# A change to a kernel

A Trainium2 kernel in raw Bass. Each change is traced through the code before it is run; then its result is given, and at the end why.

## The inputs

From the reference program:

~~~python
D_MODEL = 1024
BATCH = 1
SEQ = 256
DEPTH = 1
CHUNK = 64
PLE_DIM = 256
HEAD_DIM = 64
SWA_HEADS = 8
SWA_KV_HEADS = 2
SWA_GROUP = SWA_HEADS // SWA_KV_HEADS
WINDOW = 128
SWA_BLOCK = WINDOW
FOX_HEADS = 8
FOX_BLOCK = 128
D_FF = 4 * D_MODEL
N_BRANCH = 2
RMS_EPS = 1e-6
SWA_Q = SWA_HEADS * HEAD_DIM
SWA_KV = SWA_KV_HEADS * HEAD_DIM
FOX_W = FOX_HEADS * HEAD_DIM
GATE_W = N_BRANCH * D_MODEL
SPLIT_POINTS = tuple(np.cumsum([SWA_Q, SWA_KV, SWA_KV, FOX_W, FOX_W, FOX_W, FOX_HEADS]).tolist())
D_IN = SPLIT_POINTS[-1] + GATE_W
N_HEADS_A = 8
HEAD_DIM_A = 64
ROT_DIM = HEAD_DIM_A // 4
ROPE_THETA = 500000.0
N_HEADS_IDX = 8
HEAD_DIM_IDX = 64
TOPK_MAX = 256
Q_BLOCK = 128
N_HEADS_R = 4
HEAD_DIM_RK = 128
HEAD_DIM_RV = 256
RET_CHUNK = 128
RET_THETA = 10000.0
D_FF_2 = 2816
NORM_EPS = 1e-6
NEG = -1e30
D_IN_2 = sum(SPLIT_SIZES)
_drawn_inputs = setup_inputs
def setup_inputs(seed=0):
    out = dict(first_inputs(seed))
    for name, value in second_inputs(seed + 1).items():
        if name != "x":
            out[name + "_2"] = value
    return out
def setup_inputs(seed=0):
    import zlib
    import numpy as np
    out = dict(_drawn_inputs(seed))
    spreads = {}
    factors = {'g_mix': 6.805,
     'swa_sinks': 8.0,
     'g_mlp': 3.138,
     'g_ple': 132.809,
     'g_final': 2.716,
     'b_ada_2': 4.975,
     'norm1_w_2': 8.0,
     'gn_w_2': 8.0,
     'norm2_w_2': 8.0,
     'final_norm_w_2': 24.104}
    for name, (base, spread) in spreads.items():
        noise = np.random.default_rng([zlib.crc32(name.encode()), seed]).standard_normal(out[name].shape)
        drawn = base * np.exp(spread * noise) if base else spread * noise
        out[name] = __import__('jax').numpy.asarray(drawn.astype(out[name].dtype))
    for name, factor in factors.items():
        out[name] = (out[name] * factor).astype(out[name].dtype)
    return out
~~~

## The kernel

This version passes the check below. Parts that the changes do not touch are left out, as marked.

~~~python
from contextlib import ExitStack
import numpy as np
import concourse.bass as bass
from concourse import mybir
P = 128
F32 = mybir.dt.float32
F32R = mybir.dt.float32r
BF16 = mybir.dt.bfloat16
ALU = mybir.AluOpType
ACT = mybir.ActivationFunctionType
AX = mybir.AxisListType
SEQ = 256
TILES = SEQ // P
D = 1024
KT = D // P
HD = 64
HEADS = 8
EPS = 1e-6
# ... lines 19 to 76 left out
SIGNALS = {
# ... lines 78 to 84 left out
    "hi_done": "ACT: units' upper halves", "lo_done": "DVE: units' lower halves, the raw slot is free",
# ... lines 86 to 89 left out
    "wt_done": "PE: banks transposed", "wt_hi": "ACT: their upper halves", "wt_lo": "DVE: their lower halves, the bank is free",
    "affine": "DVE: modulated contraction tiles", "affine_lo": "DVE: lower halves of modulated pairs",
    "squares": "ACT: sums of squares", "ms_done": "DVE: mean squares", "rstd_done": "Pool: rstd", "rows_left": "DVE: a tile's left half times its root", "rows_right": "ACT: its right half",
    "half_done": "DVE: rstd / 2", "nr8_done": "DVE: -rstd / 8", "h_done": "DVE: quarters of the residual",
# ... lines 94 to 97 left out
    "cum_done": "PE: cumulative sums", "cum_hi": "ACT: their upper halves", "cum_lo": "DVE: their lower halves",
    "scores_done": "PE: minus scores", "rmin_done": "DVE: row minima", "exp_done": "ACT: exponentials", "probs_done": "DVE: probabilities",
    "pt_done": "PE: probabilities transposed", "pt_copied": "ACT: their copy", "pv_done": "PE: heads' outputs",
    "aT_hi": "ACT: pairs of heads, upper halves", "aT_lo": "DVE: pairs of heads, lower halves",
    "index_done": "PE: index heads' products", "index_relu": "ACT: their relu", "index_sum": "DVE: heads added", "selected": "DVE: mask of the selected keys",
    "kq_done": "PE: keys by queries", "decayed": "DVE: times the decay", "av_done": "PE: heads' outputs", "gvar": "DVE: variance + eps",
    "grstd": "Pool: rstd of the group norm", "gshift": "DVE: -mean * rstd", "og_done": "ACT: normed heads", "y_gated": "DVE: gated heads' tiles",
    "gr_done": "DVE: silu gates' tiles", "gn_half": "DVE: group norm's weight / 2",
    "gated": "DVE: branches times their gates", "mixed_done": "DVE: merged halves' tiles",
    "hid_minor": "ACT: copies of the minor products of hidden units", "hid_sums": "DVE: hidden units out of their banks", "relu": "ACT: relu tiles", "squared": "ACT: squared tiles", "first_bank": "PE: first of the two banks of a chunk of hidden units", "hid_hi": "ACT: upper halves",
    "hid_lo": "DVE: lower halves", "pT_done": "PE: p transposed", "pT_hi": "ACT: upper half", "pT_lo": "DVE: lower half",
# ... lines 109 to 113 left out
    "ffn_minor": "ACT: copies of the minor products of a chunk's gate and up part", "ffn_sums": "DVE: a chunk's gate (odd counts) and up part (even) out of their banks", "ffn_tanh": "ACT: tanh(gate / 2)", "ffn_silu": "DVE: twice silu", "ffn_hid": "DVE: twice the hidden units",     "ffn_hi": "ACT: upper halves", "ffn_lo": "DVE: lower halves", "ffn_out": "PE: the output's banks", "out_gated": "DVE: units of w_out times the gate's columns",
# ... lines 115 to 119 left out
    def add(self, loads, slot=None):
# ... lines 121 to 132 left out
def build(nc, x, p, g_mix, w_in, b_forget, swa_sinks, w_br_swa, w_br_fox, w_mix_out, g_mlp, w_ff1, w_ff2,
# ... lines 134 to 149 left out
        for half in range(2):
# ... lines 151 to 153 left out
    for half, kp in SQUARE:
# ... lines 155 to 172 left out
    for half in range(2):
# ... lines 174 to 181 left out
    for half in range(2):
# ... lines 183 to 185 left out
    for half in range(2):
# ... lines 187 to 189 left out
    for half, kp in SQUARE:
        st.add([(0, 512, pair(w_out_2, kp, 512 * half, 512))])
    U_FN = len(st.slot)
    FN_CHUNKS = D_FF_2 // 256
    def fn_slot():
        return (len(st.slot) - U_FN) % FFN_RAW
    for j in range(FN_CHUNKS + 1):
# ... lines 197 to 200 left out
        if j:
            for kk in range(2):
                src = wide(w_ffn_down_2, 2 * (j - 1) + kk)
                st.add([(0, 512, src)] if j < FN_CHUNKS else [(d, 256, src[:, :, d:d + 256]) for d in (0, 256)], fn_slot())
    U_END = len(st.slot)
    U_FNL = U_FN + 4
    U_FNE = U_END - 2
    for u in range(U_FN, U_FN + FFN_RAW):
        assert st.previous(u) <= u - FFN_RAW
    assert U_FFL % RAW == 0 and 12 % SPLIT == 0
    with ExitStack() as ctx:
        def sb(name, shape, dt=F32):
            return ctx.enter_context(nc.sbuf_tensor(name, shape, dt))
        sems = {name: ctx.enter_context(nc.semaphore(name)) for name in SIGNALS}
        def sem(name):
            return sems[name]
# ... lines 217 to 223 left out
        h = sb("h", [P, TILES, D])
        nat = sb("nat", [P, 2, TILES, 512])
# ... lines 226 to 229 left out
        halves = sb("halves", [P, 32])
# ... lines 231 to 236 left out
        gate_b = sb("gate_b", [P, 2, D])
# ... lines 238 to 248 left out
        rstd = sm(14).rearrange("p (k t) -> p k t", t=2)
        ms = sm(14).rearrange("p (k t) -> p k t", t=2)
        sq = sm(28).rearrange("p (k i t) -> p k i t", i=2, t=2)
# ... lines 252 to 296 left out
        gates = z(9472, TILES, 2, D)
        ada_acc = z(0, 6 * D)
        ada_raw = z(6 * D, 4, 1536)
        p_sb = z(6 * D + 6144, TILES, SEQ)
        pg = z(8 * D, TILES, D)
        g_row = z(12800, D)
        pp0 = z(6 * D, 512)
        ada_rows = z(6 * D + 512, 512)
        gate_rows = z(6 * D + 1024, 512)
# ... lines 306 to 315 left out
        vr = z(11136, TILES, D)
        gr = z(13184, TILES, D)
# ... lines 318 to 320 left out
        grow2 = z(10752, D)
# ... lines 322 to 333 left out
        def _(sp):
            def load(u):
# ... lines 336 to 338 left out
                for d, n, src in st.loads[u]:
                    sp.dma_start(raw[:, st.slot[u], :, d:d + n], src).then_inc(landed[st.slot[u]], 16)
# ... lines 341 to 358 left out
            with sp.Fori(1, FF_CHUNKS) as j:
                for r in range(8):
                    sp.wait_ge(lo_done, j * 8 + (U_FFL + r - RAW - 7))
                    if r < 4:
                        src = ff1.rearrange("(k p) n -> p k n", p=P)[:, 2 * r:2 * r + 2, bass.ds(j * 512, 512)]
                    else:
                        src = ff2.rearrange("(k p) (h n) -> p k h n", p=P, n=512)[:, bass.ds(j * 4 + (r - 8), 1), :, :].rearrange("p k h n -> p (k h) n")
                    sp.dma_start(raw[:, st.slot[U_FFL + r], :, :], src).then_inc(landed[st.slot[U_FFL + r]], 16)
            for u in range(U_FFE, U_FNL):
                load(u)
            with sp.Fori(0, (FN_CHUNKS - 1) // 2) as i:
                for q in range(12):
# ... lines 371 to 373 left out
                    if e < 4:
                        for d, w in ((0, w_ffn_gate_2), (256, w_ffn_up_2)):
                            src = w.rearrange("(k p) n -> p k n", p=P)[:, 2 * e:2 * e + 2, bass.ds(i * 512 + 256 * j0, 256)]
                            sp.dma_start(raw[:, st.slot[u], :, d:d + 256], src).then_inc(landed[st.slot[u]], 16)
                    else:
                        src = w_ffn_down_2.rearrange("(k p) (h n) -> p k h n", p=P, n=512)[
                            :, bass.ds(i * 4 + (2 * (j0 - 1) + e - 4), 1), :, :].rearrange("p k h n -> p (k h) n")
                        sp.dma_start(raw[:, st.slot[u], :, :], src).then_inc(landed[st.slot[u]], 16)
# ... lines 382 to 390 left out
        def _(pool):
            roots = [0]
            def root(k, n=1, t0=0, t1=TILES):
                roots[0] += 1
                pool.wait_ge(sem("ms_done"), roots[0])
                nc.gpsimd.tensor_tensor(rstd[:, k:k + n, t0:t1], ms[:, k:k + n, t0:t1], neg_half[:, :, t0:t1][:, 0:n], ALU.pow)\
# ... lines 397 to 408 left out
            for i, v in enumerate((2, 5)):
                pool.dma_start(gate_b[0:1, i, :], b_ada_2[None, v * D:(v + 1) * D]).then_inc(sem("gate_bias_in"), 16)
# ... lines 411 to 423 left out
            for i, v in enumerate((2, 5)):
                part = ada_acc[0:1, v * D:(v + 1) * D]
# ... lines 426 to 454 left out
        def _(act):
            done = [0]
            def split_hi(u, n, landed_at, used_at):
                if U_WO <= u < U_FN:
# ... lines 459 to 464 left out
            def split_to(u_last):
                for u in range(done[0], u_last + 1):
                    split_hi(u, spans(u), st.landed[u], u - SPLIT + 1 if u >= SPLIT else None)
                done[0] = max(done[0], u_last + 1)
            wt = [0]
            def wide_hi(banks, dst, kt0, scale=None, bias=None):
                for i, b in enumerate(banks):
                    act.wait_ge(sem("wt_done"), wt[0] + 1)
                    for kk in range(2):
                        kt = kt0 + 2 * i + kk
                        src = B[:, b, kk * SEQ:(kk + 1) * SEQ]
# ... lines 476 to 478 left out
                        elif bias is None:
                            last = nc.scalar.activation(dst[:, kt, :], src, ACT.Copy, scale=vec[:, scale + kt:scale + kt + 1])
                        else:
                            last = nc.scalar.activation(dst[:, kt, :], src, ACT.Identity, scale=scale[:, kt:kt + 1], bias=bias[:, kt:kt + 1])
# ... lines 483 to 485 left out
            def squares(k, half, ready, count, src=None, tiles=range(TILES)):
                src = h if src is None else src
                for t in tiles:
                    if ready is not None:
                        act.wait_ge(ready, count + t)
                    if squared_so_far[0]:
                        act.wait_ge(sem("squares"), squared_so_far[0])
                    nc.scalar.activation(junk[:, :], src[:, t, 512 * half:512 * half + 512], ACT.Square, scale=D ** -0.5,
                                         accum_out=sq[:, k, half, t:t + 1]).then_inc(sem("squares"), 1)
                    squared_so_far[0] += 1
# ... lines 496 to 511 left out
            def to_nat(k, t, src, scale, dst=None):
                return nc.scalar.activation(nat[:, k % 2, t, 0:512] if dst is None else dst, src, ACT.Copy, scale=scale)
# ... lines 514 to 537 left out
            squares(0, 0, None, 0)
            split_to(5)
            squares(0, 1, None, 0)
            split_to(AHEAD + 3)
            act.wait_ge(sem("nr8_done"), 1)
            for c in range(5):
# ... lines 544 to 549 left out
                for t in range(TILES):
                    bank = B[:, 2 * (c % 2) + t, :]
                    r = rstd[:, 0, t:t + 1]
                    if c == 1:
                        for dup in range(2):
                            to_nat(1, t, bank[:, 0:P].rearrange("p (g d) -> p g d", g=2), r,
                                   nat[:, 1, t, 0:2 * P].rearrange("p (g u d) -> p g u d", g=2, u=2)[:, :, dup, :])
# ... lines 557 to 604 left out
            for half in range(2):
                squares(1, half, sem("h_done"), 2 * half + 1)
            split_to(U_FF + 1 + AHEAD)
            def hidden_minor(j_done, chunks):
                for b in range(2):
# ... lines 610 to 613 left out
                    nc.scalar.activation(nat[:, 0, b, :].rearrange("p (k n) -> p k n", k=2), B[:, 2 * b:2 * b + 2, SEQ:2 * SEQ], ACT.Copy)\
                        .then_inc(sem("hid_minor"), 1)
            def relu2(count):
                for b in range(2):
                    act.wait_ge(sem("hid_sums"), count - 1 + b)
                    nc.scalar.activation(nat[:, 0, b, :], nat[:, 0, b, :], ACT.Relu).then_inc(sem("relu"), 1)
            def square(count):
                for b in range(2):
                    act.wait_ge(sem("relu"), count - 1 + b)
                    nc.scalar.activation(nat[:, 1, b, :], nat[:, 0, b, :], ACT.Square).then_inc(sem("squared"), 1)
            def hidden_hi(b, count):
                act.wait_ge(sem("squared"), count)
                nc.scalar.activation(xT_hi[:, 2 * b:2 * b + 2, :], nat[:, 1, b, :].rearrange("p (k n) -> p k n", k=2),
                                     ACT.Copy).then_inc(sem("hid_hi"), 1)
            split_to(U_FF + 3 + AHEAD)
            for b in range(2):
# ... lines 630 to 633 left out
                nc.scalar.activation(nat[:, 0, b, :], B[:, 2 + b, :], ACT.Relu).then_inc(sem("relu"), 1)
# ... lines 635 to 665 left out
            def ple_gate(half, t):
                nc.scalar.activation(pg[:, t, 512 * half:512 * half + 512], B[:, 4 + 2 * half + t, :], ACT.Tanh,
                                     scale=half_rstd[:, 1, t:t + 1]).then_inc(sem("pg_exp"), 1)
            def root_rows(k, t, src):
                act.wait_ge(sem("rstd_done"), {4: 4, 5: 6}[k] + t)
                nc.scalar.activation(nat[:, t, 1, :], src[:, t, 512:D], ACT.Copy, scale=rstd[:, k, t:t + 1]).then_inc(sem("rows_right"), 1)
            def ple_squares(half, t, which=(0, 1)):
                if 0 in which:
                    squares(3, half, sem("h_done"), 9 + 2 * half, tiles=(t,))
                if 1 in which:
                    squares(4, half, sem("hg_done"), 1 + 2 * half, pg, tiles=(t,))
            split_to(U_PG + 3)
            for half in range(2):
                squares(2, half, sem("h_done"), 2 * half + 5)
# ... lines 680 to 689 left out
            ple_squares(0, 1, (0,))
            act.wait_ge(sem("last_first_tile"), 2)
            ple_gate(1, 0)
            split_to(U_IN2)
            ple_squares(1, 0)
            split_to(U_IN2 + 1)
            ple_squares(0, 1, (1,))
            root_rows(4, 0, pg)
            act.wait_ge(units_used, U_PG + 8)
            ple_gate(1, 1)
            modulated = [0]
            def modulate(bank, kt0, a, b, buf, pairs=(0, 1)):
                if 0 in pairs:
                    act.wait_ge(sem("wt_done"), wt[0] + 1)
                    wt[0] += 1
                    modulated[0] += 1
                    if modulated[0] > 3:
                        act.wait_ge(sem("affine_lo"), 2 * (modulated[0] - 3))
                v = buf[:, (modulated[0] - 1) % 3, :]
                for pair in pairs:
                    for kk in (2 * pair, 2 * pair + 1):
                        k = kt0 + kk
                        m = nc.scalar.activation(v[:, kk * P:(kk + 1) * P], B[:, bank, kk * P:(kk + 1) * P], ACT.Identity,
                                                 scale=a[:, k:k + 1], bias=b[:, k:k + 1])
                    m.then_inc(sem("affine"), 1)
            act.wait_ge(sem("mod_1"), 1)
            modulate(1, 0, gate_a1, ada_col[:, 0:8], temp)
# ... lines 717 to 723 stand in the diff
            for q in range(60):
                u = U_IN2 + q
                split_to(u + AHEAD)
                c = q // 4
                if q == 1:
                    act.wait_ge(sem("gate_sum"), 1)
                    nc.scalar.activation(gate_rows, B[:, 4, :], ACT.Copy).then_inc(sem("gate_rows_out"), 1)
                if q % 4 == 3:
                    act.wait_ge(units_used, u + 1)
                    if c in (2, 3, 5, 6):
                        act.wait_ge(sem("natT_bank"), {2: 9, 3: 10, 5: 12, 6: 14}[c])
                    for t in range(TILES):
                        bank = B[:, 2 * (c % 2) + t, :]
                        if c == 0:
                            to_nat(0, t, bank[:, 0:SEQ], HD ** -0.5, nat[:, 0, t, SEQ:2 * SEQ])
                            for dup in range(2):
                                to_nat(1, t, bank[:, SEQ:SEQ + HD], 1.0, nat[:, 1, t, dup * HD:(dup + 1) * HD])
                            last = to_nat(1, t, bank[:, SEQ + HD:SEQ + HD + 8], HEADS ** -0.5, iw[:, t, :])
                        elif c == 1:
                            last = to_nat(0, t, bank[:, 0:SEQ], HD ** -0.5, nat[:, 0, t, 0:SEQ])
                        elif c in (2, 3, 5, 6):
                            last = to_nat({2: 0, 3: 1, 5: 0, 6: 1}[c], t, bank, -HD ** -0.5 if c == 2 else 1.0)
                        elif c == 4:
                            act.wait_ge(sem("pads_zero"), 7)
                            last = to_nat(0, t, bank.rearrange("p (h d) -> p h d", d=HD), 1.0, values(vs_pad)[:, t, :, :])
                        elif c in (7, 8):
                            last = to_nat(0, t, bank, 1.0, vr[:, t, 512 * (c - 7):512 * (c - 6)])
# ... lines 751 to 757 left out
                if 13 <= q < 21:
                    i = q - 13
                    act.wait_ge(sem("index_done"), i + 1)
                    if i >= 2:
                        act.wait_ge(sem("index_sum"), i - 1)
                    nc.scalar.activation(prob[:, i % 2, :], B[:, 4 + i % 2, 0:KEYS], ACT.Relu).then_inc(sem("index_relu"), 1)
                if 35 <= q < 43:
                    head_pt(q - 19)
                if 33 <= q < 41:
                    head_exp(q - 17, False)
                if q in (37, 39, 41, 43):
                    head_out_hi((q - 37) // 2 + 8, (q - 37) // 2)
                if q >= 47 and (q - 47) % 3 == 0 and (q - 47) // 3 < R_HEADS:
                    i = (q - 47) // 3
                    act.wait_ge(sem("gshift"), i + 1)
                    if i >= 2:
                        act.wait_ge(sem("y_gated"), 2 * i - 2)
                    for t in range(TILES):
                        last = nc.scalar.activation(nat[:, i % 2, t, 0:R_DV], B[:, 6 + i % 2, t * R_DV:(t + 1) * R_DV], ACT.Identity,
                                                    scale=grstd[:, i, t:t + 1], bias=gshift[:, i, t:t + 1])
                    last.then_inc(sem("og_done"), 1)
            wide_hi((4, 5), xT_hi, 0, V_GN)
            wide_hi((6, 7), xT_hi, 4, V_GN)
            split_to(U_WO)
            wide_hi((2, 3), sT_hi, 0)
            split_to(U_WO + 1 + AHEAD)
            wide_hi((0, 1), sT_hi, 4)
# ... lines 785 to 798 stand in the diff
            modulate(7, 4, gate_a2, ada_col[:, 16:24], temp2)
            def ffn_hi(par, count):
                act.wait_ge(sem("ffn_hid"), count)
                nc.scalar.activation(sT_hi[:, 2 * par:2 * par + 2, :], ffn_hid[:, par, :].rearrange("p (k n) -> p k n", k=2),
                                     ACT.Copy).then_inc(sem("ffn_hi"), 1)
            def ffn_minor(par, count, used):
                act.wait_ge(sem("first_bank"), count)
                for i, v in enumerate((ffn_gate, ffn_hid)):
                    if i:
                        act.wait_ge(units_used, used)
                    nc.scalar.activation(v[:, par, :].rearrange("p (k n) -> p k n", k=2), B[:, 2 * i:2 * i + 2, SEQ:2 * SEQ], ACT.Copy)\
                        .then_inc(sem("ffn_minor"), 1)
            def ffn_tanh(par, sums):
                act.wait_ge(sem("ffn_sums"), sums)
                nc.scalar.activation(ffn_act[:, par, :], ffn_gate[:, par, :], ACT.Tanh, scale=0.5).then_inc(sem("ffn_tanh"), 1)
            split_to(U_FN + 3 + FFN_AHEAD)
            ffn_minor(0, FF_CHUNKS + 1, U_FN + 4)
            ffn_tanh(0, 1)
            ffn_hi(0, 1)
            with act.Fori(0, (FN_CHUNKS - 1) // 2) as i:
                def ffn_split(q):
                    u = U_FNL + q
                    per = 64 if len(st.loads[u]) == 2 else 32
                    act.wait_ge(landed[st.slot[u]], i * per + st.landed[u])
                    act.wait_ge(units_used, i * 12 + (u - SPLIT + 1))
                    nc.scalar.activation(w_hi[:, u % SPLIT, :, :], raw[:, st.slot[u], :, :], ACT.Copy).then_inc(hi_done, 1)
                for half in range(2):
# ... lines 826 to 834 left out
            for t in range(TILES):
                for half in range(2):
                    squares(6, half, sem("h_done"), 17 + t + half, tiles=(t,))
        @block.vector
        def _(dve):
            done = [0]
            chain = [0]
            def link(ins):
                chain[0] += 1
                ins.then_inc(sem("dve_chain"), 1)
                dve.wait_ge(sem("dve_chain"), chain[0])
            def split_to(u_last):
                for u in range(done[0], u_last + 1):
                    dve.wait_ge(hi_done, u + 1)
                    n = spans(u)
                    nc.vector.tensor_tensor(w_lo[:, u % SPLIT, :, 0:n], raw[:, st.slot[u], :, 0:n],
                                            w_hi[:, u % SPLIT, :, 0:n].bitcast(F32), ALU.subtract).then_inc(lo_done, 1)
                done[0] = max(done[0], u_last + 1)
# ... lines 853 to 867 left out
            def mean_square_of(k, t, count):
                dve.wait_ge(sem("squares"), count)
                nc.vector.scalar_tensor_tensor(ms[:, k, t:t + 1], sq[:, k, 0, t:t + 1], EPS, sq[:, k, 1, t:t + 1], ALU.add,
                                               ALU.add).then_inc(sem("ms_done"), 1)
            def mean_square(k, count):
                dve.wait_ge(sem("squares"), count)
                return nc.vector.scalar_tensor_tensor(ms[:, k, :], sq[:, k, 0, :], EPS, sq[:, k, 1, :], ALU.add, ALU.add)
# ... lines 875 to 905 left out
            def head_norm(n, swa):
                dve.wait_ge(sem("exp_done"), n + 1)
                if swa:
                    link(nc.vector.tensor_tensor(psum_e[:, n, :], psum_e[:, n, :], esink[:, n, :], ALU.add))
                link(nc.vector.reciprocal(rden[:, n, :], psum_e[:, n, :]))
# ... lines 911 to 920 left out
            nc.vector.memset(halves[:, :], 0.5)
# ... lines 922 to 945 left out
            mean_square(0, 4).then_inc(sem("ms_done"), 1)
            dve.wait_ge(sem("rstd_done"), 1)
            nc.vector.tensor_scalar(half_rstd[:, 0, :], rstd[:, 0, :], 0.5, None, ALU.mult).then_inc(sem("half_done"), 1)
            nc.vector.tensor_scalar(nr8, rstd[:, 0, :], -HD ** -0.5, None, ALU.mult).then_inc(sem("nr8_done"), 1)
# ... lines 950 to 1001 left out
            def merge(half, count):
                for t in range(TILES):
                    dve.wait_ge(sem("gated"), count + t + 1)
                    nc.vector.tensor_tensor(nat[:, half, t, :], gates[:, t, 0, 512 * half:512 * half + 512],
                                            gates[:, t, 1, 512 * half:512 * half + 512], ALU.add).then_inc(sem("mixed_done"), 1)
            def add_h(t, half, bank, factor=1.0):
                v = h[:, t, 512 * half:512 * half + 512]
                nc.vector.scalar_tensor_tensor(v, B[:, bank, :], factor, v, ALU.mult, ALU.add).then_inc(sem("h_done"), 1)
# ... lines 1010 to 1038 left out
            link(nc.vector.tensor_scalar(ctmp, ctmp, 0.5, 0.5, ALU.mult, ALU.add))
            link(nc.vector.tensor_tensor(silu_c, ctmp, vec[:, V_C:V_C + 8], ALU.mult))
# ... lines 1041 to 1048 left out
            mean_square(1, 8).then_inc(sem("ms_done"), 1)
# ... lines 1050 to 1053 left out
            def hidden_lo(i, count):
                    dve.wait_ge(sem("hid_hi"), count)
                    nc.vector.tensor_tensor(xT_lo[:, 2 * i:2 * i + 2, :], nat[:, 1, i, :].rearrange("p (k n) -> p k n", k=2),
                                            xT_hi[:, 2 * i:2 * i + 2, :].bitcast(F32), ALU.subtract).then_inc(sem("hid_lo"), 1)
            def hidden_sums(count):
                for b in range(2):
                    v = nat[:, 0, b, :].rearrange("p (k n) -> p k n", k=2)
# ... lines 1061 to 1090 left out
            link(nc.vector.tensor_tensor(rstd2, rstd[:, 1, :], rstd[:, 1, :], ALU.mult))
# ... lines 1092 to 1097 left out
            split_to(U_PG + 2)
            wide_lo((6, 7), sT_hi, sT_lo, 4, V_GPLE)
            def add_ple(half, tiles):
                for t in tiles:
                    v = pg[:, t, 512 * half:512 * half + 512]
                    dve.wait_ge(sem("pg_exp"), 2 * half + t + 1)
                    link(nc.vector.scalar_tensor_tensor(v, v, 1.0, B[:, 2 * t + half, :] if t or half else pp0, ALU.add, ALU.mult))
                    hv = h[:, t, 512 * half:512 * half + 512]
                    nc.vector.scalar_tensor_tensor(hv, v, 0.5, hv, ALU.mult, ALU.add).then_inc(sem("h_done"), 1)
                    dve.wait_ge(sem("h_done"), 9 + 2 * half + t)
                    nc.vector.tensor_tensor(v, hv, g_row[:, 512 * half:512 * half + 512], ALU.mult).then_inc(sem("hg_done"), 1)
            dve.wait_ge(sem("g_row_in"), 16)
            split_to(U_PG + 3)
            mean_square(2, 12).then_inc(sem("ms_done"), 1)
            split_to(U_PG + 4)
            dve.wait_ge(sem("rstd_done"), 3)
            nc.vector.tensor_scalar(half_rstd[:, 1, :], rstd[:, 2, :], 0.5, None, ALU.mult).then_inc(sem("half_done"), 1)
            split_to(U_PG + 5)
            split_to(U_PG + 6)
            add_ple(0, (0,))
            split_to(U_PG + 7)
            add_ple(0, (1,))
            add_ple(1, (0,))
            split_to(U_IN2)
            def ple_mean_squares(t):
                dve.wait_ge(sem("squares"), 17 + 3 * t)
                one = slice(t, t + 1)
# ... lines 1125 to 1133 stand in the diff
                    modulated[0] += 1
                i = modulated[0] - 1
                rows = slice(t * P, (t + 1) * P)
                v = buf[:, i % 3, :].rearrange("p (k n) -> p k n", k=4)
                for pair in pairs:
                    k = kt0 + 2 * pair
                    dve.wait_ge(sem("affine"), 2 * i + pair + 1)
                    link(nc.vector.tensor_copy(xT_hi[:, k:k + 2, rows], v[:, 2 * pair:2 * pair + 2, :]))
                    nc.vector.tensor_tensor(xT_lo[:, k:k + 2, rows], v[:, 2 * pair:2 * pair + 2, :], xT_hi[:, k:k + 2, rows].bitcast(F32),
                                            ALU.subtract).then_inc(sem("affine_lo"), 1)
            ple_mean_squares(0)
            dve.wait_ge(sem("ada_cols"), 1)
            for i, v in enumerate((0, 3)):
                link(nc.vector.tensor_tensor(ada_col[:, 16 * i:16 * i + 16], B[:, 0, 16 * i:16 * i + 16],
                                             vec[:, V_BADA + 8 * v:V_BADA + 8 * v + 16], ALU.add))
                nc.vector.scalar_tensor_tensor((gate_a1, gate_a2)[i], ada_col[:, 16 * i + 8:16 * i + 16], 1.0,
                                               vec[:, (V_NORM1, V_NORM2)[i]:(V_NORM1, V_NORM2)[i] + 8], ALU.add, ALU.mult)\
                    .then_inc(sem(f"mod_{i + 1}"), 1)
            root_rows(4, 4, 0, pg)
            nc.vector.tensor_scalar(vec[:, V_GN:V_GN + 8], vec[:, V_GN:V_GN + 8], 0.5, None, ALU.mult).then_inc(sem("gn_half"), 1)
            split_to(U_IN2 + 1)
            add_ple(1, (1,))
# ... lines 1156 to 1162 stand in the diff
            split_modulated(1, 0, temp)
            split_modulated(1, 4, temp)
            split_to(U_IN2 + 5)
            for t in range(TILES):
                nc.vector.tensor_scalar(h[:, t, :], pg[:, t, :], rstd[:, 3, t:t + 1], None, ALU.mult).then_inc(sem("y_ready"), 1)
            def rotate(x1, x2, cos, sin, shape):
                n = int(np.prod(shape))
                names = dict(zip("abc", shape))
                v = [temp[:, i, 0:n].rearrange("p (a b c) -> p a b c", **names) for i in range(3)]
                nc.vector.tensor_tensor(v[0], x1, cos, ALU.mult)
                nc.vector.tensor_tensor(v[1], x2, sin, ALU.mult)
                link(nc.vector.tensor_tensor(v[2], x1, sin, ALU.mult))
                nc.vector.tensor_tensor(x1, v[0], v[1], ALU.subtract)
                link(nc.vector.tensor_tensor(x2, x2, cos, ALU.mult))
                nc.vector.tensor_tensor(x2, v[2], x2, ALU.add).then_inc(sem("roped"), 1)
            def rope(k, heads):
                v = nat[:, k % 2, :, 0:heads * HD].rearrange("p t (h d) -> p t h d", d=HD)
                tab = [cst[:, c:c + 16].rearrange("p (t d) -> p t d", t=2)[:, :, None, :].to_broadcast([P, 2, heads, 8]) for c in (C_COS_A, C_SIN_A)]
                rotate(v[:, :, :, 0:8], v[:, :, :, 8:16], *tab, (2, heads, 8))
            def rope_full(k):
                v = nat[:, k % 2, :, :].rearrange("p t (h d) -> p t h d", d=R_DK)
                tab = [cst[:, c:c + P].rearrange("p (t d) -> p t d", t=2)[:, :, None, :].to_broadcast([P, 2, R_HEADS, 64]) for c in (C_COS_R, C_SIN_R)]
                rotate(v[:, :, :, 0:64], v[:, :, :, 64:128], *tab, (2, R_HEADS, 64))
            TOP_ROUNDS = (21, 22, 23, 25, 26, 27, 29, 30)
            ROPE = {8: ((4, HEADS), (5, 2)), 12: ((6, HEADS),), 16: ((7, HEADS),)}
            COPY = {11: (4, iqT, (6, 7), 2), 16: (6, qsT, (6, 7), 2), 28: (8, qrT, (6, 7), 2), 32: (9, krT, (6, 7), 2)}
            COPY_HALVES = {12: (5, ik_pad, (6,), 1, 5), 20: (7, ks_pad, (6, 7), 2, 6)}
            for q in range(60):
# ... lines 1191 to 1212 left out
                if 13 <= q < 21:
                    i = q - 13
                    if i == 0:
                        link(nc.vector.tensor_scalar(score, causal, -1.0, 0.0, ALU.mult, ALU.add))
# ... lines 1217 to 1223 left out
                if q in TOP_ROUNDS:
# ... lines 1225 to 1227 left out
                    src = work if i else score
                    for t, (k0, k1) in enumerate(TILE_KEYS):
                        last = nc.vector.max(top8[:, t, :], src[:, k0:k1])
                    link(last)
                    for t, (k0, k1) in enumerate(TILE_KEYS):
                        last = nc.vector.match_replace(work[:, k0:k1], top8[:, t, :], src[:, k0:k1], TAKEN)
                    link(last)
                if q == 31:
                    link(nc.vector.tensor_scalar(work, work, TAKEN / 2, BIG, ALU.is_gt, ALU.mult))
# ... lines 1237 to 1251 left out
                if q >= 46 and (q - 46) % 3 == 0 and (q - 46) // 3 < R_HEADS:
# ... lines 1253 to 1256 left out
                    link(last)
                    for t in range(TILES):
                        last = nc.vector.bn_aggr(mv[:, i, t, :], bns[:, i, t, :])
                    link(last)
                    nc.vector.tensor_scalar(gvar[:, i, :], mv[:, i, :, 1], EPS, None, ALU.add).then_inc(sem("gvar"), 1)
# ... lines 1262 to 1266 left out
                if q >= 48 and (q - 48) % 3 == 0 and (q - 48) // 3 < R_HEADS:
                    i = (q - 48) // 3
                    dve.wait_ge(sem("og_done"), i + 1)
                    for t in range(TILES):
                        v = gr[:, t, i * R_DV:(i + 1) * R_DV]
                        nc.vector.tensor_tensor(v, nat[:, i % 2, t, 0:R_DV], v, ALU.mult).then_inc(sem("y_gated"), 1)
# ... lines 1273 to 1278 left out
            def merge2(half, count):
                for t in range(TILES):
                    dve.wait_ge(sem("gated"), count + t + 1)
                    nc.vector.tensor_tensor(nat[:, half, t, :], gates2[0, half][:, t, :], gates2[1, half][:, t, :], ALU.add)\
                        .then_inc(sem("mixed_done"), 1)
            def add_gated(t, half, bank, g, i):
                v = temp[:, i % 2, :]
                if i >= 2:
                    dve.wait_ge(sem("h_done"), 12 + 4 * g + i - 1)
                link(nc.vector.tensor_tensor(v, B[:, bank, :], gate_b[:, g, 512 * half:512 * half + 512], ALU.mult))
                hv = h[:, t, 512 * half:512 * half + 512]
                nc.vector.tensor_tensor(hv, v, hv, ALU.add).then_inc(sem("h_done"), 1)
# ... lines 1291 to 1297 left out
            def add_out(t, half, bank):
                v = h[:, t, 512 * half:512 * half + 512]
                nc.vector.tensor_tensor(v, B[:, bank, :], v, ALU.add).then_inc(sem("h_done"), 1)
# ... lines 1301 to 1304 left out
            gate_branch2(0, 0, 2)
            gate_branch2(0, 1, 0)
            split_to(U_RP + 2 + AHEAD)
            gate_out((0, 1))
            dve.wait_ge(units_used, U_RP + 4)
            gate_branch2(1, 0, 4)
            split_to(U_RP + 6)
            merge2(0, 12)
            split_to(U_WO)
            gate_out((2, 3, 4))
            wide_lo((2, 3), sT_hi, sT_lo, 0)
            split_to(U_WO + 1)
            dve.wait_ge(units_used, U_WO)
            gate_branch2(1, 1, 6)
            split_to(U_WO + 2)
            merge2(1, 14)
            split_to(U_WO + 1 + AHEAD)
            gate_out((5,))
            wide_lo((0, 1), sT_hi, sT_lo, 4)
            gate_out((6,))
            split_to(U_WO + 5)
            gate_out((7,))
            split_to(U_WO + 7)
            for half in range(2):
                dve.wait_ge(sem("last_first_tile"), 3 + half)
                add_out(0, half, 4 + 2 * half)
            mean_square_of(5, 0, 22)
# ... lines 1332 to 1346 stand in the diff
            split_to(U_FN + 3)
            split_modulated(1, 4, temp2, (1,))
            def ffn_lo(par, count):
                dve.wait_ge(sem("ffn_hi"), count)
                nc.vector.tensor_tensor(sT_lo[:, 2 * par:2 * par + 2, :], ffn_hid[:, par, :].rearrange("p (k n) -> p k n", k=2),
                                        sT_hi[:, 2 * par:2 * par + 2, :].bitcast(F32), ALU.subtract).then_inc(sem("ffn_lo"), 1)
            def ffn_hidden(par, count, minor):
                for i, v in enumerate((ffn_gate, ffn_hid)):
                    v = v[:, par, :].rearrange("p (k n) -> p k n", k=2)
                    dve.wait_ge(sem("ffn_minor"), minor + i)
                    nc.vector.tensor_tensor(v, B[:, 2 * i:2 * i + 2, 0:SEQ], v, ALU.add).then_inc(sem("ffn_sums"), 1)
                dve.wait_ge(sem("ffn_tanh"), count)
                a = ffn_act[:, par, :]
                nc.vector.scalar_tensor_tensor(a, a, 1.0, ffn_gate[:, par, :], ALU.add, ALU.mult).then_inc(sem("ffn_silu"), 1)
                dve.wait_ge(sem("ffn_silu"), count)
                nc.vector.tensor_tensor(ffn_hid[:, par, :], ffn_hid[:, par, :], a, ALU.mult).then_inc(sem("ffn_hid"), 1)
            split_to(U_FN + 3 + FFN_AHEAD)
            ffn_hidden(0, 1, 1)
            ffn_lo(0, 1)
            with dve.Fori(0, (FN_CHUNKS - 1) // 2) as i:
                def ffn_split(q):
                    u = U_FNL + q
                    dve.wait_ge(hi_done, i * 12 + (u + 1))
                    nc.vector.tensor_tensor(w_lo[:, u % SPLIT, :, :], raw[:, st.slot[u], :, :],
                                            w_hi[:, u % SPLIT, :, :].bitcast(F32), ALU.subtract).then_inc(lo_done, 1)
                for half in range(2):
                    for q in range(FFN_AHEAD, 4 + FFN_AHEAD):
                        ffn_split(6 * half + q)
                    ffn_hidden(1 - half, i * 2 + (half + 2), i * 4 + (2 * half + 3))
                    for q in range(4 + FFN_AHEAD, 6 + FFN_AHEAD):
                        ffn_split(6 * half + q)
                    ffn_lo(1 - half, i * 2 + (half + 2))
            done[0] = U_FNE + FFN_AHEAD
            split_to(U_END - 1)
            def final_norm(t, halves=(0, 1)):
                dve.wait_ge(sem("rstd_done"), 8 + t)
                for half in halves:
                    hv = h[:, t, 512 * half:512 * half + 512]
                    nc.vector.scalar_tensor_tensor(hv, hv, rstd[:, 6, t:t + 1], grow2[:, 512 * half:512 * half + 512], ALU.mult,
                                                   ALU.mult).then_inc(sem("y_ready"), 1)
# ... lines 1387 to 1398 stand in the diff
        def _(pe):
            def mm3(bank, xh, xl, wh, wl, start, stop):
                nc.tensor.matmul(bank, xh, wh, start=start, stop=False)
                nc.tensor.matmul(bank, xh, wl, start=False, stop=False)
                return nc.tensor.matmul(bank, xl, wh, start=False, stop=stop)
            def unit_pair(u, xh, xl, kt0, banks, first, last, n=None):
                n = spans(u) if n is None else n
                s = u % SPLIT
                for kk in range(2):
                    for t in range(TILES):
                        rows = slice(t * P, (t + 1) * P)
                        m = mm3(B[:, banks[t], 0:n], xh[:, kt0 + kk, rows], xl[:, kt0 + kk, rows],
                                w_hi[:, s, kk, 0:n], w_lo[:, s, kk, 0:n], first and kk == 0, last and kk == 1)
                m.then_inc(units_used, 1)
            def unit_T(u, xh, xl, kt0, banks, first, last):
                s = u % SPLIT
                for i in range(4):
                    bank, c0 = banks[i // 2], SEQ * (i % 2)
                    cols = slice(i * P, (i + 1) * P)
                    for kk in range(2):
                        o, xk, xlk = B[:, bank, c0:c0 + SEQ], xh[:, kt0 + kk, :], xl[:, kt0 + kk, :]
                        nc.tensor.matmul(o, w_hi[:, s, kk, cols], xk, start=first and kk == 0 and i % 2 == 0, stop=False)
                        nc.tensor.matmul(o, w_hi[:, s, kk, cols], xlk, start=False, stop=False)
                        m = nc.tensor.matmul(o, w_lo[:, s, kk, cols], xk, start=False, stop=last and kk == 1 and i % 2 == 1)
                    if last and i == 1:
                        m.then_inc(sem("first_bank"), 1)
                m.then_inc(units_used, 1)
# ... lines 1426 to 1454 left out
            def unit_T2_second(u, x2, kt0, last, tiles=range(4)):
                s = u % SPLIT
                for i in tiles:
# ... lines 1458 to 1465 left out
                if 3 in tiles:
# ... lines 1467 to 1483 left out
            def transposes(banks, src, name, nk=2):
                for i, b in enumerate(banks):
                    for kk in range(nk):
                        for t in range(TILES):
                            m = nc.tensor.transpose(B[:, b, kk * SEQ + t * P:kk * SEQ + (t + 1) * P], src(t, 2 * i + kk), ident)
# ... lines 1489 to 1527 left out
            for c in range(5):
# ... lines 1529 to 1565 left out
                if c >= 1:
# ... lines 1567 to 1570 left out
                    if k == 1:
                        transposes((4,), lambda t, kk: nat[:, 1, t, kk * P:(kk + 1) * P], "natT_bank")
                    else:
                        transposes((4, 5), lambda t, kk: nat[:, k % 2, t, kk * P:(kk + 1) * P], "natT_bank")
# ... lines 1575 to 1626 left out
            for i in range(4):
# ... lines 1628 to 1630 left out
                if i == 2:
                    pe.wait_ge(sem("mixed_done"), 2)
                    transposes((2, 3), lambda t, k: nat[:, 0, t, k * P:(k + 1) * P], "wt_done")
            def half_rows(src, half):
                return lambda t, k: src[:, t, half * 512 + k * P:half * 512 + (k + 1) * P]
            for i, (half, kp) in enumerate(SQUARE):
# ... lines 1637 to 1645 left out
                if i == 1:
                    pe.wait_ge(sem("mixed_done"), 4)
                    transposes((0, 1), lambda t, k: nat[:, 1, t, k * P:(k + 1) * P], "wt_done")
                if i == 6:
                    pe.wait_ge(sem("h_done"), 2)
                    transposes((4, 5), half_rows(h, 0), "wt_done")
            for kp in range(4):
# ... lines 1653 to 1656 left out
                if kp == 0:
                    pe.wait_ge(sem("h_done"), 4)
# ... lines 1659 to 1680 left out
            for r in range(2):
                pe.wait_ge(lo_done, U_PP + r + 1)
                unit_wide(U_PP + r, xT_hi, xT_lo, 4 + r, ((0, 1), (2, 3)), r == 0, r == 1)
                pe.wait_ge(sem("h_done"), 6 + 2 * r)
                transposes(((4, 5), (6, 7))[r], half_rows(h, r), "wt_done")
            def ada_sums(bank, vectors, table, first, last, name):
                for c in range(4):
                    c0 = vectors[c // 2] * D + 512 * (c % 2)
# ... lines 1689 to 1709 left out
            def rooted_rows(t, banks, count):
                for half, name in enumerate(("rows_left", "rows_right")):
                    pe.wait_ge(sem(name), count)
                    for k in range(4):
                        m = nc.tensor.transpose(B[:, banks[half], k * P:(k + 1) * P], nat[:, t, half, k * P:(k + 1) * P], ident)
# ... lines 1715 to 1717 left out
            ada_sums(4, (2, 5), halves[:, :], True, True, "gate_sum")
# ... lines 1719 to 1728 left out
            for q in range(4, 60):
# ... lines 1730 to 1737 left out
                if q in NAT_T:
# ... lines 1739 to 1743 left out
                    transposes(banks, lambda t, kk: nat[:, k % 2, t, kk * P:(kk + 1) * P], "natT_bank", nk)
# ... lines 1745 to 1798 left out
            for i in range(8):
# ... lines 1800 to 1804 left out
                if i == 6:
                    pe.wait_ge(sem("mixed_done"), 6)
                    transposes((2, 3), lambda t, k: nat[:, 0, t, k * P:(k + 1) * P], "wt_done")
            for i, (half, kp) in enumerate(SQUARE[0:4]):
# ... lines 1809 to 1812 left out
                if i == 1:
                    pe.wait_ge(sem("mixed_done"), 8)
                    transposes((0, 1), lambda t, k: nat[:, 1, t, k * P:(k + 1) * P], "wt_done")
            for t in range(TILES):
                for i, (half, kp) in enumerate(SQUARE[4:8], 4):
                    u = U_WO + i
                    if t and i == 7:
                        pe.wait_ge(sem("h_done"), 14)
# ... lines 1821 to 1830 left out
            for kp in range(4):
                if kp == 3:
                    pe.wait_ge(sem("h_done"), 16)
                    rooted_rows(1, (5, 7), 4)
                pe.wait_ge(sem("affine_lo"), 8 + kp + 1)
                pe.wait_ge(hi_done, U_FN + kp + 1)
                unit_T2_first(U_FN + kp, xT, 2 * kp, kp == 0)
            for kp in range(2):
                pe.wait_ge(sem("affine_lo"), 12 + kp + 1)
                pe.wait_ge(lo_done, U_FN + kp + 1)
                unit_T2_second(U_FN + kp, xT, 2 * kp, False)
            for tiles in ((0, 1), (2, 3)):
                for kp in (2, 3):
                    pe.wait_ge(sem("affine_lo"), 12 + kp + 1)
                    pe.wait_ge(lo_done, U_FN + kp + 1)
                    unit_T2_second(U_FN + kp, xT, 2 * kp, kp == 3, tiles)
# ... lines 1847 to 1873 left out
def kernel(**inputs):
# ... lines 1875 to 1886 left out
    args.append(nc.dram_tensor("out_0_dram", (1, SEQ, D), F32, kind="ExternalOutput").ap())
    build(nc, *args)
    return run_bass_kernel_spmd(nc, [arrays], core_ids=[0]).results[0]["out_0_dram"]
~~~

## The check

Each version is built for the chip and then run in the instruction-level simulator with its race detector on. The run must end, and the outputs must be finite and agree with the reference within bounds. A version can fail by a data race, a semaphore race, a deadlock, NaN or inf, wrong values, a read of memory that it has not written, or a refusal by the build. The simulator fills memory that was never written with NaN and refuses most reads of bytes that still belong to an earlier tile.

## Change 1, to the kernel above

~~~diff
--- before.py
+++ after.py
@@ -717,7 +717,6 @@
             ple_squares(1, 1)
             split_to(U_IN2 + 2)
             modulate(2, 4, gate_a1, ada_col[:, 0:8], temp)
-            root_rows(4, 1, pg)
             split_to(U_IN2 + AHEAD)
             modulate(6, 0, gate_a1, ada_col[:, 0:8], temp)
             modulate(3, 4, gate_a1, ada_col[:, 0:8], temp)
@@ -785,14 +784,13 @@
             split_to(U_WO + 7)
             for half in range(2):
                 squares(5, half, sem("h_done"), 13 + half, tiles=(0,))
+            split_to(U_FN)
+            root_rows(5, 0, h)
             split_to(U_FN + 1)
-            root_rows(5, 0, h)
-            squares(5, 0, sem("h_done"), 14, tiles=(1,))
             act.wait_ge(sem("mod_2"), 1)
             modulate(4, 0, gate_a2, ada_col[:, 16:24], temp2)
             split_to(U_FN + 2)
             modulate(6, 4, gate_a2, ada_col[:, 16:24], temp2)
-            squares(5, 1, sem("h_done"), 15, tiles=(1,))
             split_to(U_FN + 3)
             root_rows(5, 1, h)
             modulate(5, 0, gate_a2, ada_col[:, 16:24], temp2)
@@ -1125,9 +1123,14 @@
                 nc.vector.scalar_tensor_tensor(ms[:, 3, one], sq[:, 3, 0, one], EPS, sq[:, 3, 1, one], ALU.add, ALU.add)
                 link(nc.vector.tensor_tensor(ms[:, 4, one], sq[:, 4, 0, one], sq[:, 4, 1, one], ALU.add))
                 nc.vector.scalar_tensor_tensor(ms[:, 4, one], ms[:, 3, one], EPS, ms[:, 4, one], ALU.mult, ALU.add).then_inc(sem("ms_done"), 1)
-            def root_rows(k, roots, t, src):
+            def root_rows(k, roots, t, src, halves=(0,)):
                 dve.wait_ge(sem("rstd_done"), roots)
-                nc.vector.tensor_scalar(nat[:, t, 0, :], src[:, t, 0:512], rstd[:, k, t:t + 1], None, ALU.mult).then_inc(sem("rows_left"), 1)
+                for half in halves:
+                    nc.vector.tensor_scalar(nat[:, t, half, :], src[:, t, 512 * half:512 * half + 512], rstd[:, k, t:t + 1], None, ALU.mult)\
+                        .then_inc(sem("rows_right" if half else "rows_left"), 1)
+            def square_row(t, half, before, total):
+                v = h[:, t, 512 * half:512 * half + 512]
+                return nc.vector.tensor_tensor_reduce(nat[:, 0, t, :], v, v, 1.0 / D, before, ALU.mult, ALU.add, total)
             modulated = [0]
             def split_modulated(t, kt0, buf, pairs=(0, 1)):
                 if 0 in pairs:
@@ -1156,7 +1159,7 @@
             dve.wait_ge(sem("mod_1"), 1)
             split_modulated(0, 0, temp)
             ple_mean_squares(1)
-            root_rows(4, 5, 1, pg)
+            root_rows(4, 5, 1, pg, (0, 1))
             split_to(U_IN2 + 2)
             split_modulated(0, 4, temp)
             split_to(U_IN2 + 3)
@@ -1332,15 +1335,19 @@
             root_rows(5, 6, 0, h)
             dve.wait_ge(units_used, U_WO + 6)
             add_out(1, 0, 5)
-            split_to(U_FN + 1)
+            dve.wait_ge(sem("h_done"), 15)
+            link(square_row(1, 0, EPS, sq[:, 5, 0, 1:2]))
             split_modulated(0, 0, temp2)
             dve.wait_ge(units_used, U_WO + 8)
             add_out(1, 1, 7)
             split_modulated(0, 4, temp2, (0,))
-            mean_square_of(5, 1, 24)
+            dve.wait_ge(sem("h_done"), 16)
+            square_row(1, 1, sq[:, 5, 0, 1:2], ms[:, 5, 1:2]).then_inc(sem("ms_done"), 1)
             split_modulated(0, 4, temp2, (1,))
             root_rows(5, 7, 1, h)
+            split_to(U_FN)
             split_modulated(1, 0, temp2, (0,))
+            split_to(U_FN + 1)
             split_modulated(1, 0, temp2, (1,))
             split_to(U_FN + 2)
             split_modulated(1, 4, temp2, (0,))
@@ -1387,12 +1394,12 @@
             for t in range(TILES):
                 for half in range(2):
                     if t and half:
-                        mean_square_of(6, 0, 26)
+                        mean_square_of(6, 0, 24)
                     dve.wait_ge(sem("ffn_out"), 2 * t + half + 1)
                     add_gated(t, half, 4 + t + 2 * half, 1, 2 * t + half)
             dve.wait_ge(sem("grow2_in"), 16)
             final_norm(0, (0,))
-            mean_square_of(6, 1, 28)
+            mean_square_of(6, 1, 26)
             final_norm(0, (1,))
             final_norm(1)
         @block.tensor
~~~

### Trace

**Step 1. The hunks, in order.**
- ACT, first input phase: `root_rows(4, 1, pg)` removed. It wrote `nat[:, 1, 1, :]` and incremented `rows_right`.
- ACT, after `squares(5, …, tiles=(0,))`: `split_to(U_FN)` goes in front of `root_rows(5, 0, h)`, which writes `nat[:, 0, 1, :]`. Both `squares(5, …, tiles=(1,))` are removed, with their waits on `h_done` at 15 and 16.
- DVE helpers: `root_rows` gains `halves`. New `square_row` writes `nat[:, 0, t, :]` and accumulates a [P, 1] column.
- DVE, input phase: `root_rows(4, 5, 1, pg, (0, 1))` writes `nat[:, 1, 0, :]` and `nat[:, 1, 1, :]`.
- DVE, before the second FFN: `square_row(1, 0, …)` and `square_row(1, 1, …)` replace `mean_square_of(5, 1, 24)`. `split_to(U_FN)` and `split_to(U_FN + 1)` come later.
- DVE tail: thresholds on `squares` go from 26 and 28 to 24 and 26.

**Step 2. First hunk with the fourth: counts of `rows_right`.** Increments are now ACT for (4, tile 0), value 1; DVE for (4, tile 1), value 2; ACT for (5, tile 0), value 3; ACT for (5, tile 1), value 4. The last printed PE call, `rooted_rows(1, (5, 7), 4)`, agrees with a total of 4.

Could the DVE increment satisfy PE's wait for 1 in place of ACT's? DVE issues it after `split_modulated(0, 0, temp)`, which waits on `affine`. That increment belongs to `modulate(1, 0, …)`, behind `root_rows(4, 0, pg)` in ACT's queue. The Trainium skill's TensorE page calls the ScalarE queue strict FIFO, so ACT's increment is expected first. Value 3 needs `rstd_done` at 6, whose `ms_done` increment DVE makes much later. No fault is shown.

**Step 3. The moved read of `pg`.** DVE reads `pg[:, 1, 512:1024]`, written by its own `add_ple(1, (1,))` with `hg_done`. Is that read-after-write covered? `ple_squares(1, 1)` on ACT waits `hg_done` at 3 + 1 = 4. DVE's `ple_mean_squares(1)` waits `squares` at 20, Pool answers, and `dve.wait_ge(sem("rstd_done"), roots)` with 5 follows. That chain closes it.

The bytes `nat[:, 1, 1, :]` are next written by ACT at c == 0, behind `act.wait_ge(units_used, u + 1)`, which follows the use of tile 1 by the units.

**Step 4. Counts of `squares`.** After the two PLE tiles the count is 20 (`17 + 3 * t` with t = 1). `squares(5, …, tiles=(0,))` brings 22, matching `mean_square_of(5, 0, 22)`. Removing two makes the final four run 23 to 26, so 24 and 26 are right. `squared_so_far` is a Python counter and follows. `ms_done` keeps one increment per root.

**Step 5. Arithmetic and operands of `square_row`.** The first call starts at `EPS`, scales by 1/1024 and leaves `EPS` plus half the mean in `sq[:, 5, 0, 1:2]`. It is inside `link(...)`, so the second call reads that column after a wait. The second leaves EPS plus the mean square in `ms[:, 5, 1:2]`, as before. The inputs are SBUF fp32 of width 512, and all operands cover the same 128 partitions. The `h` reads are behind `h_done` at 15 and 16, which follow `add_out(1, 0, 5)` and `add_out(1, 1, 7)`. ACT's later `root_rows(5, 1, h)` waits `rstd_done` 7, which depends on the second `square_row`, so the removed `h_done` waits are covered.

**Step 6. Where the discarded product goes.** `square_row` writes `nat[:, 0, t, :]`; with t = 1 that is `nat[:, 0, 1, :]`. In `root_rows` the indices are `nat[:, t, half, :]`, tile first and half second. ACT's `root_rows(5, 0, h)` is `nc.scalar.activation(nat[:, t, 1, :], …)` with t = 0, which is also `nat[:, 0, 1, :]`. PE reads the same 512 columns with `nat[:, t, half, k * P:(k + 1) * P]` for t = 0, half = 1, into bank 6. So the scratch lies on the right half of tile 0's rooted rows. What orders the first `square_row` against those two accesses?

**Step 7. DVE's waits up to it.** They run: `root_rows(5, 6, 0, h)`, which waits `rstd_done` 6; `units_used` at `U_WO + 6`; `add_out(1, 0, 5)`; `h_done` 15, its own increment; then `square_row(1, 0, …)`. `split_modulated(0, 0, temp2)`, the first wait on this round's `affine`, comes after it. ACT's `root_rows(5, 0, h)` waits `rstd_done` 6 as well, and follows `split_to(U_FN)`. The printed waits of the two engines share only ancestors; DVE does not wait for `rows_right`, nor ACT for `h_done` 15.

**Step 8. Does `units_used` at `U_WO + 6` imply PE has read the rows?** It means units up to index 5 of `U_WO` are finished. PE reaches the h_done wait under `if t and i == 7:`, after i = 5 and 6. The transposes of tile 0 go to banks 4 and 6, as `modulate(4, 0, …)` and `modulate(6, 4, …)` show, and those banks are freed by `add_out(0, …)`, `h_done` 13 and 14. The call itself is left out, but the printed 14 stands at i == 7, later than the value DVE waits for. DVE therefore has no wait that follows PE's read.

Both bad orders are open: DVE's squares land after ACT's rows and before PE's transposes, spoiling tile 0, or the two writes overlap. Dropping DVE's `split_to(U_FN + 1)`, which waited on `hi_done`, also took away a wait on ACT there.

**Step 9. The second `square_row`.** It follows `split_modulated(0, 4, temp2, (0,))`, which waits on `affine` from `modulate(6, 4, …)`, itself behind `wt_done` of the right half. PE has then read `nat[:, 0, 1, :]`, so this call is ordered. Only the first call is exposed.

**Step 10. Deadlock in the moved splits.** ACT's `split_to(U_FN)` needs landed data and earlier units used, not DVE's lower halves of `U_FN`. PE's `unit_T2_first` waits only `hi_done`, and the `lo_done` waits come after DVE's splits. No cycle appears in the printed lines.

**Step 11. Weighing.** Counts, arithmetic and the shared `rows_right` hold. The unordered write of `nat[:, 0, 1, :]` by DVE against ACT's write and PE's read does not depend on schedule for being unordered, so the race detector should report it before any value comparison. Wrong values would be the second consequence. The forecast is a data race.

Verdict before the run: it fails with a data race (chance of passing: 5 in 100).

### Result

The version failed with a data race.

~~~text
RaceCondition: Single-core race (core 0)
WRITE(nat) without proper synchronization with prior op READ(nat) which is PE instruction #3058, but this WRITE is only synchronized with PE instructions through #3047.
Prior Instruction I-6262 :  PE Matmult wait:S[rows_right]>=3 out=[dt.float32@B_set+3072:[[4096, 128], [1, 128]]] in=[dt.float32@cst_set:[[1316, 128], [1, 128]], dt.float32@nat_set+512:[[2048, 128], [1, 128]]] start_tensor_calc=True stop_tensor_calc=True is_transpose=True tile_size=(128, 128) tile_position=(0, 0) 
Current Instruction I-3145 : DVE TENSOR_TENSOR_REDUCE wait:S[h_done]>=15 out=[dt.float32@nat_set+512:[[2048, 128], [1, 512]], dt.float32@small_set+49:[[768, 128], [1, 1]]] in=[dt.float32@h_set+1024:[[2048, 128], [1, 512]], dt.float32@h_set+1024:[[2048, 128], [1, 512]], 0.000001, 0.0009765625] isa_opcode=174 verify=True op_name=TENSOR_TENSOR_REDUCE rd1_en=True subdim=0 shape=CustomDveShape.TTSS imm2=0.0 row=2 perf_max=0 stateful=False 
~~~

## Trying a fix

Steps 6 to 8 found this fault: DVE I-3145 writes `nat_set+512`, `nat[:, 0, 1, :]`, synchronized only through PE #3047, while PE #3058 transposes it into bank 6. The scratch needs released bytes; `nat[:, 1, 0, :]` needs no extra wait.

~~~diff
--- before.py
+++ after.py
@@ -1131,5 +1131,5 @@
             def square_row(t, half, before, total):
                 v = h[:, t, 512 * half:512 * half + 512]
-                return nc.vector.tensor_tensor_reduce(nat[:, 0, t, :], v, v, 1.0 / D, before, ALU.mult, ALU.add, total)
+                return nc.vector.tensor_tensor_reduce(nat[:, t, 0, :], v, v, 1.0 / D, before, ALU.mult, ALU.add, total)
             modulated = [0]
             def split_modulated(t, kt0, buf, pairs=(0, 1)):
~~~

Both calls now write `nat[:, 1, 0, :]`. PE's last read of it, after `mixed_done` 8, precedes the units counted by `U_WO + 6`. The first call is linked; the second reaches `root_rows(5, 7, 1, h)` through `ms_done` and `rstd_done` 7. No count or space changes. The remaining risk is a fault elsewhere, in left-out lines or moved splits, hidden by this race. A pass is likely. Chance of passing: 85 in 100.

The patched version passed the check.

The pass confirms that the single changed index clears the reported pair and that no further fault shows in the check; it was not run on a chip. The patch cures the fault without adding a wait: both products go to bytes whose earlier PE reads are done. It gives up no part of the change. That PE's read of `nat[:, 1, 0, :]` precedes the units counted by `U_WO + 6` rests in part on left-out lines, which hold the unit calls of those loops; the pass agrees with it. The moved splits passed only together with the other hunks, so none is proven alone.

## Why change 1 failed

The rule comes from the code and the message; the Trainium skill's architecture page says that engines synchronize only through semaphores and calls unsynchronized access to the same memory a real hazard. A discarded product is still a write. Before the change ACT's `squares(5, …, tiles=(1,))` did the sums and put its products in `junk`, so `nat` had no scratch write there. A chip could transpose squares in place of tile 0's rows, depending on timing (not run).

The trace in hindsight. The forecast was right. Steps 6 to 8 decided it. Step 10 is false where it says `unit_T2_first` "waits only `hi_done`": the printed loop also waits `affine_lo` at 9 to 12, and at kp == 3 `h_done` at 16. Its no-cycle conclusion still agrees with the patched version, which passed. Step 8 inferred the place of the left-out `rooted_rows` call; the message bears out the missing order. The pass agrees with the counts of steps 2 and 4 and the operands of step 5. The unordered write against ACT's write, which step 8 also raises, is not named by the message; the patched version's scratch does not have it.

To carry over. When an instruction gains a discarded output, work out which tile's bytes that scratch covers under the buffer's own index order. Then find what orders it against every other write and read of those bytes: it must come after the last use of the data they hold, and before the write that replaces the scratch.
